# A change to a kernel

A Trainium2 kernel in raw Bass. Each change is traced through the code before it is run; then its result is given, and at the end why.

## The inputs

From the reference program:

~~~python
D_MODEL = 1024
BATCH = 1
SEQ = 512
DEPTH = 2
DEC_BATCH = 8
DEC_SEQ = 8
PAST_LEN = 2048
PAGE_SIZE = 128
N_A = DEPTH // 2
N_B = DEPTH - N_A
CONV_WIDTH = 31
D_FF = 4 * D_MODEL
PLE_DIM = 256
N_HEADS = 8
QK_NOPE = 128
QK_ROPE = 64
V_HEAD = 128
KV_LORA = 512
Q_LORA = 768
ROPE_THETA = 10000.0
Q_BLOCK = 128
EPS = 1e-6
SM_SCALE = (QK_NOPE + QK_ROPE) ** -0.5
kernel_name = 'yoco_conformer_mla_decoder_step'
_drawn_inputs = setup_inputs
def setup_inputs(seed: int = 0) -> dict:
    key = jax.random.key(seed)
    ks = iter(jax.random.split(key, 48))
    def nrm(shape, scale):
        return jax.random.normal(next(ks), shape, jnp.float32) * scale
    def gain(shape):
        return 1.0 + nrm(shape, 0.05)
    n_pages = PAST_LEN // PAGE_SIZE
    n_used = DEC_BATCH * n_pages
    n_phys = n_used + n_used // 4
    page_table = jax.random.permutation(next(ks), n_phys)[:n_used].reshape(DEC_BATCH, n_pages).astype(jnp.int32)
    return {
        'x_prompt': nrm((BATCH, SEQ, D_MODEL), 1.0),
        'x_sample': nrm((DEC_BATCH, DEC_SEQ, D_MODEL), 1.0),
        'state_conv': nrm((N_A, DEC_BATCH, CONV_WIDTH - 1, D_MODEL), 1.0),
        'cache_kv_latent': nrm((n_phys, PAGE_SIZE, KV_LORA), 1.0),
        'cache_k_rope': nrm((n_phys, PAGE_SIZE, QK_ROPE), 1.0),
        'page_table': page_table,
        'p_prompt': nrm((DEPTH, BATCH, SEQ, PLE_DIM), 1.0),
        'p_sample': nrm((DEPTH, DEC_BATCH, DEC_SEQ, PLE_DIM), 1.0),
        'norm_mix_pre': gain((DEPTH, D_MODEL)),
        'norm_mix_post': gain((DEPTH, D_MODEL)),
        'norm_ff_pre': gain((DEPTH, D_MODEL)),
        'norm_ff_post': gain((DEPTH, D_MODEL)),
        'conv_pw1': nrm((N_A, D_MODEL, 2 * D_MODEL), D_MODEL ** -0.5),
        'conv_dw': nrm((N_A, CONV_WIDTH, D_MODEL), CONV_WIDTH ** -0.5),
        'conv_dw_bias': nrm((N_A, D_MODEL), 0.01),
        'conv_ln_g': gain((N_A, D_MODEL)),
        'conv_ln_b': nrm((N_A, D_MODEL), 0.01),
        'conv_pw2': nrm((N_A, D_MODEL, D_MODEL), D_MODEL ** -0.5),
        'kv_in_norm': gain((D_MODEL,)),
        'w_dkv': nrm((D_MODEL, KV_LORA + QK_ROPE), D_MODEL ** -0.5),
        'kv_norm': gain((KV_LORA,)),
        'w_uk': nrm((KV_LORA, N_HEADS, QK_NOPE), KV_LORA ** -0.5),
        'w_uv': nrm((KV_LORA, N_HEADS, V_HEAD), KV_LORA ** -0.5),
        'w_dq': nrm((N_B, D_MODEL, Q_LORA), D_MODEL ** -0.5),
        'q_norm': gain((N_B, Q_LORA)),
        'w_uq': nrm((N_B, Q_LORA, N_HEADS * (QK_NOPE + QK_ROPE)), Q_LORA ** -0.5),
        'w_o': nrm((N_B, N_HEADS * V_HEAD, D_MODEL), (N_HEADS * V_HEAD) ** -0.5),
        'w_up': nrm((DEPTH, D_MODEL, D_FF), D_MODEL ** -0.5),
        'w_down': nrm((DEPTH, D_FF, D_MODEL), D_FF ** -0.5),
        'ple_proj': nrm((DEPTH, PLE_DIM, D_MODEL), PLE_DIM ** -0.5),
        'ple_gate': nrm((DEPTH, D_MODEL, D_MODEL), D_MODEL ** -0.5),
    }
def setup_inputs(seed=0):
    import zlib
    import numpy as np
    out = dict(_drawn_inputs(seed))
    spreads = {}
    factors = {'conv_dw_bias': 2.947, 'conv_ln_b': 6.042}
    for name, (base, spread) in spreads.items():
        noise = np.random.default_rng([zlib.crc32(name.encode()), seed]).standard_normal(out[name].shape)
        drawn = base * np.exp(spread * noise) if base else spread * noise
        out[name] = __import__('jax').numpy.asarray(drawn.astype(out[name].dtype))
    for name, factor in factors.items():
        out[name] = (out[name] * factor).astype(out[name].dtype)
    return out
~~~

## The kernel

This version passes the check below. Parts that the changes do not touch are left out, as marked.

~~~python
from contextlib import ExitStack
import numpy as np
import concourse.bass as bass
from concourse import mybir
F32 = mybir.dt.float32
F32R = mybir.dt.float32r
I32 = mybir.dt.int32
ACT = mybir.ActivationFunctionType
ALU = mybir.AluOpType
AX = mybir.AxisListType
P = 128
D = 1024
# ... lines 13 to 16 left out
NS, TQ = 8, 8
# ... lines 18 to 33 left out
VW = VP + NS * VSQ
class Order:
    def __init__(self, keys):
        self.at = {k: n + 1 for n, k in enumerate(keys)}
    def __call__(self, *key):
        return self.at[key]
# ... lines 40 to 53 left out
LANDED = [16 * sum(PARTS[g % RING:g + 1:RING]) for g in range(len(PARTS))]
# ... lines 55 to 63 left out
SQ = Order([(s, h, m) for s, h in BLOCKS if s != "lm" for m in range(NT[s])])
ACC = Order([(s, h, m) for s, h in BLOCKS for m in range(NT[s])])
SUM = Order(SUMS)
ROOT = Order([(s, h) for s, h in SUMS if s != "lm"])
SCALED_BY_INPUT = ("m0", "m1", "ck", "cq")
ROW = Order([(s, h) for s, h in SUMS if s in SCALED_BY_INPUT])
# ... lines 70 to 72 left out
A = Order([(v, h, m) for v, n in SPLITS for h in range(2) for m in range(n)])
XS = ["y0", "m0", "y1", "m1"]
XU = Order([(s, h, m) for s in XS for h in range(2) for m in range(KT)])
GATE_ORDER = [(h, 2 * s + t) for s in range(4) for h in range(2) for t in range(2)]
XG = Order([(g, h, m) for g in range(2) for h, m in GATE_ORDER])
SC = Order([(s, h, m) for s in ("sw", "y0", "m0", "ck", "cq", "y1", "m1")
# ... lines 79 to 98 left out
def decoder_step(nc, io):
    with ExitStack() as ctx:
        def sb(name, shape, dt=F32):
            return ctx.enter_context(nc.sbuf_tensor(name, shape, dt))
        def sem(name):
            return ctx.enter_context(nc.semaphore(name))
        bank = [ctx.enter_context(nc.psum_tensor(f"bank{i}", [P, 512], F32)) for i in range(8)]
# ... lines 106 to 115 left out
        ident, ones = sb("ident", [P, P]), sb("ones", [P, P])
# ... lines 117 to 120 left out
        S = sb("S", [P, 8064])
# ... lines 122 to 131 left out
        QLAT = S[:, 2880:4928].rearrange("p (c q) -> p c q", c=4)
# ... lines 133 to 137 left out
        OUT, OUTN = S[0:64, 5952:6464], S[0:64, 6464:6976]
# ... lines 139 to 149 left out
        landed = [sem(f"landed{i}") for i in range(RING)]
        hi_done, lo_done, w_used, pe_read_raw = sem("hi_done"), sem("lo_done"), sem("w_used"), sem("pe_read_raw")
        unit_done, bank_free = sem("unit_done"), sem("bank_free")
        consts, ones_set, vecs, x_in, x_stage_in = sem("consts"), sem("ones_set"), sem("vecs"), sem("x_in"), sem("x_stage_in")
        turned, unturned = sem("turned"), sem("unturned")
        sq_done, acc_done, sum_done, root_done, rstd_done = (sem("sq_done"), sem("acc_done"), sem("sum_done"),
                                                             sem("root_done"), sem("rstd_done"))
        row_step = sem("row_step")
        a_hi, a_lo, x_done, sc_done = sem("a_hi"), sem("a_lo"), sem("x_done"), sem("sc_done")
        xg_done, y_out = sem("xg_done"), [sem("y_out0"), sem("y_out1")]
        out_sem = sem("out_sem")
        SG = NS // 2 * (CW - 1)
# ... lines 162 to 166 left out
        conv_step, v_done, gate_sig = sem("conv_step"), sem("v_done"), sem("gate_sig")
        state_done, state_copied = sem("state_done"), sem("state_copied")
        state_out_sem = [sem("state_out0"), sem("state_out1")]
        unturned_v, unturned_a = sem("unturned_v"), sem("unturned_a")
        sw_sig, sw_lin, sw_val = sem("sw_sig"), sem("sw_lin"), sem("sw_val")
        ck_val, b_hi, b_lo = sem("ck_val"), sem("b_hi"), sem("b_lo")
        relu_done, sq_relu, u_hi, u_lo = sem("relu_done"), sem("sq_relu"), sem("u_hi"), sem("u_lo")
        y_zero, p_in, p_turned, p_hi, p_lo = sem("y_zero"), sem("p_in"), sem("p_turned"), sem("p_hi"), sem("p_lo")
        sig_done, gated = sem("sig_done"), sem("gated")
        rope_in, rot_done, rope_step = sem("rope_in"), sem("rot_done"), sem("rope_step")
        kv_turned, kv_staged, kv_out, cs_done = sem("kv_turned"), sem("kv_staged"), sem("kv_out"), sem("cs_done")
        centred = sem("centred")
        def w_at(d):
            return d % WRING
        def unit_end(phase, h):
            last = {"pw1": 2, "pw2": 2, "dkv": 1, "dq": 2, "uq": 2, "wo": 2, "gate0": 2, "gate1": 2,
                    "ple0": 8, "ple1": 8}[phase]
            return UNIT0[phase] + UNITS[phase] - (last if h == 0 else 0)
        def up_n(h, m):
            return 4 * (m // 2) + 2 * h + m % 2
        read_before = {"sw": "pw1", "ff0": "pw2", "kv": "gate0", "mx": "dkv", "cq": "dq", "ff1": "wo"}
        gain_of = {"x0": "mix_pre0", "ff0": "ff_pre0", "g0": None, "kv": "kv_in", "mx": "mix_pre1",
                   "cq": "q_norm", "ff1": "ff_pre1", "g1": None, "sw": None}
        tokens = [(b * P, P) for b in range(4)] + [(TP, TS)]
        SLABS = {n: s for n, s, *_ in PHASES}
# ... lines 192 to 200 stand in the diff
                return x_done, XU(*key)
            if st == "sw":
                return sw_val, KT * h + m + 1
            return (ck_val, 4 * h + m + 1) if st == "ck" else (a_lo, A(*key))
        kvt_done, kvt_used = sem("kvt_done"), sem("kvt_used")
        v_mm, v_used, uk_mm, uk_used, ql_mm, ql_used = (sem("v_mm"), sem("v_used"), sem("uk_mm"), sem("uk_used"),
                                                        sem("ql_mm"), sem("ql_used"))
        s_mm, s_masked, s_max, s_exp, s_rec, p_ready = (sem("s_mm"), sem("s_masked"), sem("s_max"), sem("s_exp"),
                                                        sem("s_rec"), sem("p_ready"))
        pt_mm, pt_used, pv_mm = sem("pt_mm"), sem("pt_used"), sem("pv_mm")
        table_in, page_mm, key_hi, key_lo, score_mm, new_in, q_hi, q_lo = (
            sem("table_in"), sem("page_mm"), sem("key_hi"), sem("key_lo"), sem("score_mm"), sem("new_in"), sem("q_hi"),
            sem("q_lo"))
# ... lines 214 to 219 stand in the diff
        table = sb("table", [1, PAGES], I32)
        block = ctx.enter_context(nc.Block())
        def cache_loads(sp):
            g0 = RAW0["cache"]
            with sp.Fori(0, NS) as i:
                sp.dma_start(table[:], io["page_table"][bass.ds(i, 1), :]).then_inc(table_in, 16)
                sp.wait_ge(table_in, 16)
                sp.sem_clear(table_in)
                for j in range(RING):
                    pages = [sp.value_load(table[0:1, 4 * j + q:4 * j + q + 1], min_val=0,
                                           max_val=io["cache_kv_latent"].shape[0] - 1) for q in range(4)]
                    sp.wait_ge(pe_read_raw, 1 + j + RING * i)
# ... lines 232 to 234 left out
                    for q in range(4):
                        dst = RAW[:, (g0 + j) % RING].rearrange("p (a c) -> p a c", a=1)
                        sp.dma_start(dst[:, :, q * CL:(q + 1) * CL],
                                     io["cache_kv_latent"].rearrange("n p c -> p n c")[:, bass.ds(pages[q], 1)])\
                            .then_inc(landed[(g0 + j) % RING], 16)
                        r = 4 * CL + DR * (q // 2 + 2 * (q % 2))
                        sp.dma_start(dst[:, :, r:r + DR],
                                     io["cache_k_rope"].rearrange("n p c -> p n c")[:, bass.ds(pages[q], 1)])\
                            .then_inc(landed[(g0 + j) % RING], 16)
        @block.sync
        def _(sp):
# ... lines 246 to 252 left out
            def free(g, i=0):
                kind, j = KIND[g - RING]
                if kind == "cache":
                    sp.wait_ge(pe_read_raw, 4 + j + 1)
                    return
                if kind == "kvh":
                    sp.wait_ge(pe_read_raw, j + 1)
# ... lines 260 to 267 left out
            def mlp(layer, phase):
# ... lines 269 to 271 left out
                with sp.Fori(0, NCH) as i:
                    for j in range(RING):
# ... lines 274 to 277 left out
                        if j < 2:
                            sp.dma_start(dst.rearrange("p (c k n) -> p c k n", c=1, k=KT),
                                         up[:, bass.ds(2 * i + j, 1)]).then_inc(landed[g % RING], 16)
                        else:
                            n = (j - 2) * 512
                            sp.dma_start(dst.rearrange("p (c k n) -> p c k n", c=1, k=FC),
                                         down[:, bass.ds(i, 1), :, n:n + 512]).then_inc(landed[g % RING], 16)
# ... lines 285 to 294 left out
            sp.dma_start(ident[:], io["consts"][:, 0:P]).then_inc(consts, 16)
# ... lines 296 to 382 left out
        TOP, NM, ALPHA, PSUMS, SUMQ = (scratch[0:64, 80 + 8 * k:88 + 8 * k] for k in range(5))
        QS = flat["prod"][:, 0:256].rearrange("p (c q) -> p c q", c=4)
        QSR = flat["prod"][:, 256:384].rearrange("p (r q) -> p r q", r=2)
# ... lines 386 to 389 left out
        def col(t, j):
            return t[:, j:j + 1]
# ... lines 392 to 401 left out
        def prev(order, key, back):
            n = order.at[key] - back
            return next((k for k, v in order.at.items() if v == n), None)
        @block.scalar
        def _(act):
# ... lines 407 to 420 left out
            def root_of(st, h):
# ... lines 422 to 430 left out
                nc.scalar.activation(root[:, h, :], src, ACT.Sqrt, bias=eps[:, 0:1], scale=1.0 / (P * NT[st]))\
                    .then_inc(root_done, 1)
            def split(v, h, m, src):
# ... lines 434 to 438 left out
                if g:
                    nc.scalar.activation(half(AH, m, h), src, ACT.Copy, scale=gain(g, m)).then_inc(a_hi, 1)
# ... lines 441 to 443 left out
            for e in range(1, 26, 2):
# ... lines 445 to 449 left out
                elif e < 18:
                    nc.scalar.activation(X[:, (e - 3) // 2, TP:T], src[:, 0:TS], ACT.Copy).then_inc(unturned_a, 1)
                else:
                    nc.scalar.activation(V[:, e - 18, VP:VW].rearrange("p (s c) -> p s c", s=NS)[:, :, 0:CW - 1],
                                         src[:, 0:2 * SG].rearrange("p (s c) -> p s c", s=NS),
# ... lines 455 to 464 left out
            with act.Fori(0, 2) as i:
# ... lines 466 to 484 left out
            for h in range(2):
# ... lines 486 to 489 left out
                for m in range(KT):
# ... lines 491 to 494 left out
                    nc.scalar.activation(prod[:, n % 2, :], scaled[:, SC("sw", h, m) % 2, :], ACT.Sigmoid,
                                         bias=gain("ln_b", m), scale=gain("ln_g", m)).then_inc(sw_sig, 1)
# ... lines 497 to 511 left out
            def mlp(layer):
# ... lines 513 to 515 left out
                with act.Fori(0, NCH) as i:
# ... lines 517 to 608 left out
            for hd in range(NH):
# ... lines 610 to 615 left out
                def exp(qb):
# ... lines 617 to 621 left out
                    nc.scalar.activation(PB[n % 2][:, 0:w], bank[4 + n % 2][:, 0:w], ACT.Exp, scale=SCALE,
                                         bias=tiny[:, c + 1:c + 2], accum_out=tiny[:, c + 2:c + 3]).then_inc(s_exp, 1)
# ... lines 624 to 646 left out
            def key(c, n):
                act.wait_ge(page_mm, c + 1 + 5 * n)
                if c == 0:
                    act.wait_ge(score_mm, n + 1)
                dst, src = (BH[:, c, 0:TP], bank[4 + c][:, 0:TP]) if c < 4 else (BH[:, :, TP:T], rope_bank)
                nc.scalar.activation(dst, src, ACT.Copy).then_inc(key_hi, 1)
            def queries(i):
# ... lines 654 to 656 left out
                nc.scalar.activation(AH[:, 4:6, TP:T], QSR, ACT.Copy).then_inc(q_hi, 1)
            def new_values(i):
                act.wait_ge(new_nat, 2 + i)
                nc.scalar.activation(NEWC, bank[4][0:TQ, 0:CL], ACT.Copy).then_inc(new_nat_c, 1)
            def slab(j, i, last):
                act.wait_ge(sm_step, SM("bias", j) + NSM * i)
                nc.scalar.activation(SP, bank[0][0:64, :], ACT.Exp, scale=SCALE, bias=col(NM, j), accum_out=col(PSUMS, j))\
                    .then_inc(exp_done, 1)
                if j == 0:
                    nc.scalar.activation(PN, SN, ACT.Exp, scale=SCALE, bias=col(NM, 0), accum_out=col(PSUMS, 4))\
                        .then_inc(exp_done, 1)
                else:
# ... lines 669 to 675 stand in the diff
                nc.scalar.activation(SPT, bank[1][:, 0:256].rearrange("p (k q) -> p k q", k=4), ACT.Copy)\
# ... lines 677 to 685 stand in the diff
                if not last:
                    queries(i + 1)
                    new_values(i + 1)
            queries(0)
            for c in range(5):
                key(c, 0)
            new_values(0)
            with act.Fori(0, NS - 1) as i:
                sequence(i, False)
            sequence(NS - 1, True)
            act.wait_ge(lat_out, 1 + NS)
            hi(DENSE0["uv"])
            nc.scalar.activation(BH[:, :, 0:TP], QLAT[:, :, :], ACT.Copy).then_inc(b_hi, 1)
# ... lines 699 to 722 left out
        def _(pool):
# ... lines 724 to 728 left out
            def add(st, h, m, src, own=True):
# ... lines 730 to 739 left out
                else:
                    pool.wait_ge(acc_done, ACC(st, h, m - 1))
                    nc.gpsimd.tensor_tensor(acc[:, h, :], acc[:, h, :], src, ALU.add).then_inc(acc_done, 1)
            def scale(st, h, m, src):
# ... lines 744 to 749 left out
                nc.gpsimd.tensor_tensor(scaled[:, SC(st, h, m) % 2, :], src, R2[:, h, :], ALU.mult).then_inc(sc_done, 1)
# ... lines 751 to 753 left out
            for s, n in ((bank_free, BANKS), (w_used, WRING), (v_done, 3), (u_lo, 2), (key_lo, 5), (score_mm, 1), (new_nat, 1),
                         (lat_out, 1)):
                pool.sem_inc(s, n)
            lo(0)
            for h in range(2):
                for m in range(KT):
                    add("x0", h, m, None)
            pool.wait_ge(unturned_v, 13)
            pool.wait_ge(unturned_a, 13)
            with pool.Fori(0, 2) as i:
                for j in range(4):
                    lo(j + 1, i)
                    vm = V[:, bass.ds(4 * i + j, 1), :]
                    pool.wait_ge(gate_sig, 2 * j + 1 + 8 * i)
                    nc.gpsimd.tensor_tensor(vm[:, 0, CW - 1:CW - 1 + H], scaled[:, 0, :], prod[:, 0, :], ALU.mult)\
                        .then_inc(v_done, 1)
                    pool.wait_ge(gate_sig, 2 * j + 2 + 8 * i)
                    nc.gpsimd.tensor_tensor(vm[:, 0, CW - 1 + H:VP], scaled[:, 1, 0:TP - H], prod[:, 1, 0:TP - H],
                                            ALU.mult).then_inc(v_done, 1)
                    nc.gpsimd.tensor_tensor(
                        vm[:, 0, VP:VW].rearrange("p (s c) -> p s c", s=NS)[:, :, CW - 1:VSQ],
                        scaled[:, 1, TP - H:H].rearrange("p (s c) -> p s c", s=NS),
                        prod[:, 1, TP - H:H].rearrange("p (s c) -> p s c", s=NS), ALU.mult).then_inc(v_done, 1)
            for h in range(2):
                for m in range(KT):
                    pool.wait_ge(conv_step, 2 * CW * (m + 1))
                    add("lm", h, m, half(Y, m, h))
            for h in range(2):
                for m in range(KT):
                    add("lv", h, m, None)
                for m in range(KT):
                    scale("sw", h, m, half(Y, m, h))
# ... lines 786 to 788 left out
            def after_mixer(st, stx):
                for h in range(2):
                    for m in range(KT):
                        add(st, h, m, None)
                    for m in range(KT):
                        scale(st, h, m, half(Y, m, h))
                        if m:
                            add(stx, h, m - 1, None)
                    add(stx, h, KT - 1, None)
                    pool.wait_ge(sc_done, SC(st, h, KT - 1))
                    nc.gpsimd.memset(Y[:, :, h * H:(h + 1) * H], 0.0).then_inc(y_zero, 1)
            def mlp(layer):
                phase = f"mlp{layer}"
                d0, b0 = DENSE0[phase], UP * NCH * layer
                with pool.Fori(0, NCH) as i:
# ... lines 804 to 812 left out
                for h in range(2):
                    for m in range(KT):
                        add(st, h, m, None)
                for h in range(2):
                    for m in range(KT):
                        scale(st, h, m, half(Y, m, h))
# ... lines 819 to 825 left out
            for h in range(2):
                for m in range(KT):
                    add("x2", h, m, None)
            lo_steps("dkv")
            lo_steps("dq")
            for h in range(2):
                for m in range(4):
                    add("ck", h, m, None)
            for h in range(2):
                for m in range(4):
                    scale("ck", h, m, half(CK, m, h))
            for h in range(2):
                for m in range(6):
                    add("cq", h, m, None)
            for h in range(2):
                for m in range(6):
                    scale("cq", h, m, half(Y, m, h))
# ... lines 843 to 851 left out
        def _(dve):
# ... lines 853 to 857 left out
            def lo(v, h, m, src):
                dve.wait_ge(a_hi, A(v, h, m))
                g = gain_of[v]
                if g:
                    nc.vector.scalar_tensor_tensor(out=half(AL, m, h), in0=src, scalar=gain(g, m),
                                                   in1=half(AH, m, h).bitcast(F32), op0=ALU.mult, op1=ALU.subtract)\
# ... lines 864 to 867 left out
            def row(st, h):
                dve.wait_ge(sum_done, SUM(st, h))
                f = R1[:, h, :]
                if st in ("m0", "m1"):
                    link(nc.vector.tensor_tensor(acc[:, h, :], f, f, ALU.mult))
                    f = acc[:, h, :]
                link(nc.vector.tensor_tensor(R2[:, h, :], f, f, ALU.mult))
                nc.vector.tensor_tensor(root[:, h, :], bank[4 + h][:, 0:H], R2[:, h, :], ALU.mult).then_inc(row_step, 1)
            def rstd(st, h):
                dve.wait_ge(root_done, ROOT(st, h))
                if st in SCALED_BY_INPUT:
                    link(nc.vector.reciprocal(root[:, h, :], root[:, h, :]))
                    f = acc[:, h, :] if st in ("m0", "m1") else R1[:, h, :]
                    nc.vector.tensor_tensor(R2[:, h, :], root[:, h, :], f, ALU.mult).then_inc(rstd_done, 1)
                else:
                    r = R1 if st[0] == "x" else R2
                    nc.vector.reciprocal(r[:, h, :], root[:, h, :]).then_inc(rstd_done, 1)
            def update(st, h, post, v):
                for m in range(KT + 1):
                    if m < KT:
                        dve.wait_ge(sc_done, SC(st, h, m))
                        nc.vector.scalar_tensor_tensor(out=half(X, m, h), in0=scaled[:, SC(st, h, m) % 2, :],
                                                       scalar=gain(post, m), in1=half(X, m, h), op0=ALU.mult,
                                                       op1=ALU.add).then_inc(x_done, 1)
# ... lines 892 to 899 left out
            for e in range(0, 26, 2):
# ... lines 901 to 904 left out
                elif e < 18:
                    nc.vector.tensor_copy(X[:, (e - 2) // 2, 0:TP], src[:, 0:TP]).then_inc(unturned_v, 1)
                else:
                    nc.vector.tensor_copy(V[:, e - 18, VP:VW].rearrange("p (s c) -> p s c", s=NS)[:, :, 0:CW - 1],
                                          src[:, 0:2 * SG].rearrange("p (s c) -> p s c", s=NS)).then_inc(unturned_v, 1)
# ... lines 910 to 917 left out
            with dve.Fori(0, 2) as i:
                for j in range(4):
# ... lines 920 to 929 left out
                    gm = gains[:, bass.ds(GCOL["dw_bias"] + 4 * i + j, 1)]
                    wm = taps[:, bass.ds(4 * i + j, 1), :]
                    dve.wait_ge(v_done, 3 * j + 6 + 12 * i)
                    for c in range(CW):
                        for part in range(2):
                            if part == 0:
                                dst, src = ym[:, 0, 0:TP], vm[:, 0, c:c + TP]
                            else:
                                dst = ym[:, 0, TP:T].rearrange("p (s t) -> p s t", s=NS)
                                src = vm[:, 0, VP:VW].rearrange("p (s c) -> p s c", s=NS)[:, :, c:c + TQ]
                            w = wm[:, 0, c:c + 1]
                            if c == 0:
                                nc.vector.tensor_scalar(dst, src, w, gm, ALU.mult, ALU.add).then_inc(conv_step, 1)
                            else:
                                dve.wait_ge(conv_step, 2 * CW * j + 2 * c + part - 1 + 8 * CW * i)
                                nc.vector.scalar_tensor_tensor(out=dst, in0=src, scalar=w, in1=dst, op0=ALU.mult,
                                                               op1=ALU.add).then_inc(conv_step, 1)
            dve.wait_ge(conv_step, 2 * CW * KT)
            for h in range(2):
                dve.wait_ge(sum_done, SUM("lm", h))
                nc.vector.tensor_scalar(R2[:, h, :], bank[4 + h][:, 0:H], 1.0 / D, None, ALU.mult).then_inc(rstd_done, 1)
# ... lines 951 to 955 left out
            for h in range(2):
                rstd("lv", h)
                for m in range(KT + 1):
                    if m < KT:
                        n, k = KT * h + m, SC("sw", h, m) % 2
                        dve.wait_ge(sw_sig, n + 1)
                        nc.vector.tensor_scalar(scaled[:, k, :], scaled[:, k, :], gain("ln_g", m), gain("ln_b", m),
                                                ALU.mult, ALU.add).then_inc(sw_lin, 1)
                        dve.wait_ge(sw_lin, n + 1)
                        nc.vector.tensor_tensor(prod[:, n % 2, :], prod[:, n % 2, :], scaled[:, k, :], ALU.mult)\
# ... lines 966 to 973 left out
            def mlp(layer):
# ... lines 975 to 977 left out
                with dve.Fori(0, NCH) as i:
                    for n in range(UP):
                        dve.wait_ge(relu_done, b0 + n + 1 + UP * i)
                        dve.wait_ge(u_lo, b0 + n + 1 + UP * i)
                        nc.vector.tensor_tensor(prod[:, n % 2, :], scaled[:, n % 2, :], bank[(u0 + n) % BANKS][:, 0:H],
                                                ALU.mult).then_inc(bank_free, 1)
                    for n in range(UP, CHUNK):
# ... lines 985 to 987 left out
                        nc.vector.tensor_tensor(half(Y, m, h), half(Y, m, h), bank[(u0 + n) % BANKS][:, 0:H], ALU.add)\
# ... lines 989 to 1010 left out
                for n, (h, m) in enumerate(GATE_ORDER):
                    u = ug + n
                    dve.wait_ge(sig_done, 16 * layer + n + 1)
                    nc.vector.tensor_tensor(scaled[:, n % 2, :], prod[:, n % 2, :], half(Y, m, h), ALU.mult)\
                        .then_inc(bank_free, 1)
                    dve.wait_ge(bank_free, freed(u))
                    nc.vector.tensor_tensor(half(X, m, h), half(X, m, h), scaled[:, n % 2, :], ALU.add)\
# ... lines 1018 to 1030 left out
            link(nc.vector.tensor_tensor(KR, KR, r1, ALU.mult))
# ... lines 1032 to 1038 left out
            for h in range(2):
                for m in range(4):
                    dve.wait_ge(sc_done, SC("ck", h, m))
                    nc.vector.tensor_scalar(half(CK, m, h), scaled[:, SC("ck", h, m) % 2, :], gain("kv_norm", m), None,
                                            ALU.mult).then_inc(ck_val, 1)
# ... lines 1044 to 1054 left out
            def rotate(n, t):
                dve.wait_ge(rot_done, n + 1)
                for b, c0, c1 in ((6, 0, TP), (7, TP, T)):
                    nc.vector.tensor_tensor(flat["prod"][:, c0:c1], bank[b][:, 0:c1 - c0], SIN[:, c0:c1], ALU.mult)\
                        .then_inc(rope_step, 1)
                nc.vector.tensor_tensor(t, t, COS, ALU.mult).then_inc(rope_step, 1)
                dve.wait_ge(rope_step, 4 * n + 3)
                nc.vector.tensor_tensor(t, t, flat["prod"][:, 0:T], ALU.add).then_inc(rope_step, 1)
# ... lines 1063 to 1073 left out
            for e in range(2):
                for r in range(2):
                    nc.vector.tensor_copy(DUP[:, e, DR * r:DR * r + DR], ident[:, DR * e:DR * e + DR]).then_inc(dup_set, 1)
            dve.wait_ge(qrs_mm, 1)
            nc.vector.tensor_copy(QRS.rearrange("p (s h t) -> p h s t", s=NS, h=NH),
                                  bank[5][:, 0:512].rearrange("p (h s t) -> p h s t", s=NS, h=NH)).then_inc(qrs_c, 1)
            dve.wait_ge(consts, 48)
            dve.wait_ge(kv_out, 32 * 5)
            for hd in range(NH):
# ... lines 1083 to 1091 left out
                nc.vector.tensor_copy(QLAT.rearrange("p c (s h t) -> p c s h t", s=NS, h=NH)[:, :, :, hd, :],
                                      bank[3][:, 0:256].rearrange("p (c s t) -> p c s t", c=4, s=NS))\
                    .then_inc(ql_used, 1)
                def top(qb):
# ... lines 1096 to 1098 left out
                    nc.vector.tensor_tensor(b[:, qb * P:(qb + 1) * P], b[:, qb * P:(qb + 1) * P], cmask, ALU.add)\
# ... lines 1100 to 1103 left out
                    nc.vector.tensor_scalar(tiny[:, c + 1:c + 2], tiny[:, c:c + 1], -SCALE, None, ALU.mult)\
                        .then_inc(s_max, 1)
                def norm(qb):
                    n, c = 4 * hd + qb, 4 * ((4 * hd + qb) % 2)
                    dve.wait_ge(s_exp, n + 1)
                    nc.vector.reciprocal(tiny[:, c + 3:c + 4], tiny[:, c + 2:c + 3]).then_inc(s_rec, 1)
                    dve.wait_ge(s_rec, n + 1)
                    w = (qb + 1) * P
                    nc.vector.tensor_scalar(PB[n % 2][:, 0:w], PB[n % 2][:, 0:w], tiny[:, c + 3:c + 4], None,
                                            ALU.mult).then_inc(p_ready, 1)
                top(0)
                top(1)
                norm(0)
                top(2)
                norm(1)
                top(3)
# ... lines 1120 to 1126 left out
            def gather(i):
                dve.wait_ge(new_nat, i + 1)
                nc.vector.tensor_copy(NK, CS[:, :, bass.ds(TQ * i, TQ)]).then_inc(new_in, 1)
                nc.vector.tensor_copy(NKR, KR[0:DR, bass.ds(TP + TQ * i, TQ)]).then_inc(new_in, 1)
                nc.vector.tensor_copy(QS, QLAT[:, :, bass.ds(64 * i, 64)]).then_inc(new_in, 1)
                for r in range(2):
                    rows = slice(DR * r, DR * r + DR)
                    nc.vector.tensor_copy(QSR[rows, r, :], QRS[rows, bass.ds(64 * i, 64)]).then_inc(new_in, 1)
            def queries(i):
# ... lines 1136 to 1138 left out
                nc.vector.tensor_tensor(AL[:, 4:6, TP:T], QSR, AH[:, 4:6, TP:T].bitcast(F32), ALU.subtract)\
                    .then_inc(q_lo, 1)
            def key(c, n):
                dve.wait_ge(key_hi, c + 1 + 5 * n)
                dst, part, src = (BL[:, c, 0:TP], BH[:, c, 0:TP], bank[4 + c][:, 0:TP]) if c < 4 else \
                    (BL[:, :, TP:T], BH[:, :, TP:T], rope_bank)
                nc.vector.tensor_tensor(dst, src, part.bitcast(F32), ALU.subtract).then_inc(key_lo, 1)
            def step(ins):
                ins.then_inc(sm_step, 1)
            def new_top(i):
                dve.wait_ge(new_mm, 1 + i)
# ... lines 1150 to 1156 stand in the diff
                step(nc.vector.tensor_reduce(col(TOP, j), bank[0][0:64, :], AX.X, ALU.max))
                dve.wait_ge(sm_step, SM("top", j) + NSM * i)
                if j == 0:
# ... lines 1160 to 1165 stand in the diff
                    if j == 3:
                        queries(i + 1)
# ... lines 1168 to 1203 stand in the diff
            for hd in range(NH):
                dve.wait_ge(a_hi, A("o", 1, hd))
                nc.vector.tensor_tensor(AL[:, hd, TP:T], bank[hd % 4][:, 0:TS], AH[:, hd, TP:T].bitcast(F32),
                                        ALU.subtract).then_inc(a_lo, 1)
            after_mixer("wo", "y1", "mix_post1", "ff1", "x3")
            mlp(1)
            for b, (t0, n) in enumerate(tokens):
                dve.wait_ge(y_turned, 2 * b + 2)
                if b >= 2:
                    dve.wait_ge(y_out[b % 2], 16 * (b // 2))
# ... lines 1214 to 1216 left out
        def _(pe):
            def three(out, wsl, hl, first, last, kslices):
                (wh, wl), (xh, xl) = wsl, hl
                nc.tensor.matmul(out, wh, xh, start=first, stop=False)
                nc.tensor.matmul(out, wh, xl, start=False, stop=False)
                return nc.tensor.matmul(out, wl, xh, start=False, stop=last)
# ... lines 1223 to 1247 left out
            def product(phase, kt, n, tiles, v, slabs=None, src=None):
                u = UNIT0[phase]
                for j in range(SLABS[phase]):
# ... lines 1251 to 1268 left out
                    pe.sem_inc(w_used, 1)
# ... lines 1270 to 1272 left out
            for e in range(26):
# ... lines 1274 to 1277 left out
                if e == 0:
                    ins = nc.tensor.transpose(dst[:, 0:NG], flat["prod"][0:NG, 0:P], ident[0:NG, 0:NG])
                elif e == 1:
                    for m in range(KT):
                        ins = nc.tensor.transpose(dst[:, m * CW:(m + 1) * CW], taps_stage[0:CW, m * P:(m + 1) * P],
                                                  ident[0:CW, 0:CW])
                elif e < 18:
                    m = (e - 2) // 2
                    if e % 2 == 0:
                        for b in range(4):
                            ins = nc.tensor.transpose(dst[:, b * P:(b + 1) * P],
                                                      yflat[:, b * D + m * P:b * D + (m + 1) * P], ident[:, :])
                    else:
                        ins = nc.tensor.transpose(dst[:, 0:TS], x_stage[0:TS, m * P:(m + 1) * P], ident[0:TS, 0:TS])
                else:
                    m = e - 18
                    for g in range(2):
                        ins = nc.tensor.transpose(dst[:, g * SG:(g + 1) * SG], state_stage[0:SG, g, m * P:(m + 1) * P],
                                                  ident[0:SG, 0:SG])
# ... lines 1297 to 1300 left out
            with pe.Fori(0, 2) as i:
                for j in range(4):
# ... lines 1303 to 1314 left out
                    pe.sem_inc(w_used, 1)
            pe.wait_ge(rstd_done, RSTD("x0", 1))
            for e, (m, g) in enumerate(STATES):
# ... lines 1318 to 1320 left out
                for q in range(4):
# ... lines 1322 to 1326 left out
                    ins = nc.tensor.transpose(bank[4 + e % 4][0:CW - 1, q * P:(q + 1) * P], rows, ident[:, :])
# ... lines 1328 to 1335 left out
            def mlp(layer):
                phase = f"mlp{layer}"
                d0, u0, b0 = DENSE0[phase], UNIT0[phase], UP * NCH * layer
                with pe.Fori(0, NCH) as i:
                    n = 0
                    for j in range(4):
# ... lines 1342 to 1360 left out
                        pe.sem_inc(w_used, 1)
# ... lines 1362 to 1364 left out
                for e in range(4):
# ... lines 1366 to 1368 left out
                    if part == 0:
                        for b in range(4):
                            ins = nc.tensor.transpose(bank[6][:, b * P:(b + 1) * P], p_stage[:, b, kt * P:(kt + 1) * P],
                                                      ident[:, :])
                    else:
                        ins = nc.tensor.transpose(bank[7][:, 0:TS], p_stage[0:TS, 4, kt * P:(kt + 1) * P],
                                                  ident[0:TS, 0:TS])
# ... lines 1376 to 1398 left out
            for j in range(6):
# ... lines 1400 to 1412 left out
                pe.sem_inc(w_used, 1)
                if j < 5:
# ... lines 1415 to 1419 left out
                    for c in range(4):
                        nc.tensor.transpose(bank[4][0:n, c * P:(c + 1) * P], CK[:, c, t0:t0 + n], ident[:, :])
                    nc.tensor.transpose(bank[5][0:n, 0:DR], KR[0:DR, t0:t0 + n], ident[0:DR, 0:DR])\
# ... lines 1423 to 1435 left out
            for hd in range(NH):
# ... lines 1437 to 1458 left out
                if e == 1:
                    pe.wait_ge(v_mm, hd + 1)
                    pe.sem_inc(w_used, 1)
                for k in range(4):
                    a = k * 256 + e * P
                    ins = nc.tensor.transpose(bank[2][:, k * P:(k + 1) * P], slot[:, a:a + P], ident[:, :])
                ins.then_inc(uk_mm, 1)
                if e == 1:
                    pe.wait_ge(uk_mm, hd + 1)
                    pe.sem_inc(pe_read_raw, 1)
# ... lines 1469 to 1483 left out
                def turn(qb):
# ... lines 1485 to 1488 left out
                    for k in range(qb + 1):
                        ins = nc.tensor.transpose(bank[6][:, k * P:(k + 1) * P], PB[n % 2][:, k * P:(k + 1) * P],
                                                  ident[:, :])
# ... lines 1492 to 1512 left out
            def page_slab(j, c):
                src = RAW[:, (g0 + j) % RING]
                if c < 4:
                    for q in range(4):
                        ins = nc.tensor.transpose(bank[4 + c][:, q * P:(q + 1) * P],
                                                  src[:, q * CL + c * P:q * CL + (c + 1) * P], ident[:, :])
                else:
                    for q in range(2):
                        a = 4 * CL + q * P
                        ins = nc.tensor.transpose(bank[3][:, q * P:(q + 1) * P], src[:, a:a + P], ident[:, :])
                ins.then_inc(page_mm, 1)
            def keys(j, i, cs):
                if 0 in cs:
# ... lines 1526 to 1532 stand in the diff
                    page_slab(j, c)
            def new_keys(i):
                pe.wait_ge(new_in, 5 + 5 * i)
                pe.wait_ge(key_lo, 10 + 20 * i)
                dst = bank[3][0:64, 256:264]
                for c in range(4):
                    nc.tensor.matmul(dst, QS[:, c, :], NK[:, c, :], start=c == 0, stop=False)
                nc.tensor.matmul(dst, QSR[0:DR, 0, :], NKR, start=False, stop=True).then_inc(new_mm, 1)
                for c in range(4):
                    ins = nc.tensor.transpose(bank[4][0:TQ, c * P:(c + 1) * P], NK[:, c, :], ident[:, :])
# ... lines 1543 to 1555 left out
            def turn(j, i):
                pe.wait_ge(exp_done, (2 if j == 0 else 2 * j + 1) + 8 * i)
                pe.sem_inc(seen, 1)
                for k in range(4):
                    ins = nc.tensor.transpose(bank[1][:, k * 64:(k + 1) * 64], SP[:, k * P:(k + 1) * P],
                                              ident[0:64, 0:64])
                if j == 0:
                    ins = nc.tensor.transpose(bank[1][0:TQ, 256:320], PN, ident[0:64, 0:64])
                ins.then_inc(spt_mm, 1)
            def values(j, i):
                pe.wait_ge(spt_c, (j + 2 if j else 2) + 5 * i)
# ... lines 1567 to 1604 stand in the diff
                if hd % 4 == 0:
                    slab_ready(d)
                if hd >= 4:
                    pe.wait_ge(a_lo, A("o", 1, hd - 4))
                for k in range(4):
                    a = k * 512 + (hd % 4) * P
                    rhs = [t[:, k, 0:TP].rearrange("p (s h t) -> p s h t", s=NS, h=NH)[:, :, hd, :] for t in (BH, BL)]
                    ins = three(bank[hd % 4][:, 0:TS].rearrange("p (s t) -> p s t", s=NS),
                                (WH[:, d % WRING, a:a + P], WL[:, d % WRING, a:a + P]), rhs, k == 0, k == 3, None)
                ins.then_inc(uv_mm, 1)
                if hd % 4 == 3:
                    pe.wait_ge(uv_mm, hd + 1)
                    pe.sem_inc(w_used, 1)
# ... lines 1618 to 1623 left out
            for b, (t0, n) in enumerate(tokens):
                for q in range(2):
                    if b >= 2:
                        pe.wait_ge(y_copied_v if q else y_copied_a, b - 1)
                    for m in range(4):
                        ins = nc.tensor.transpose(bank[4 + 2 * (b % 2) + q][0:n, m * P:(m + 1) * P],
                                                  X[:, 4 * q + m, t0:t0 + n], ident[:, :])
# ... lines 1631 to 1635 left out
_OUTS = [("y_prompt", (1, TP, D)), ("y_sample", (NS, TQ, D)), ("new_conv_prompt", (1, 1, CW - 1, D)),
         ("new_conv_sample", (1, NS, CW - 1, D)), ("new_kv_prompt", (1, TP, CL)), ("new_kr_prompt", (1, TP, DR)),
         ("new_kv_sample", (NS, TQ, CL)), ("new_kr_sample", (NS, TQ, DR))]
def shape_constants():
# ... lines 1640 to 1646 left out
    pos = np.concatenate([np.arange(TP), np.tile(PAGES * PAGE + np.arange(TQ), NS)]).astype(np.float32)
# ... lines 1648 to 1671 left out
~~~

## The check

Each version is built for the chip and then run in the instruction-level simulator with its race detector on. The run must end, and the outputs must be finite and agree with the reference within bounds. A version can fail by a data race, a semaphore race, a deadlock, NaN or inf, wrong values, a read of memory that it has not written, or a refusal by the build. The simulator fills memory that was never written with NaN and refuses most reads of bytes that still belong to an earlier tile.

## Change 1, to the kernel above

~~~diff
--- before.py
+++ after.py
@@ -192,9 +192,9 @@
         KR_STEP = 7
         STATES = [(m, g) for m in range(KT) for g in range(2)] + [(None, 0), (None, 1)]
         NORM_OF = {"sw": "lv"}
-        SM = Order([("mask",), ("new_top",)] + [(w, j) for j in range(4) for w in ("top", "bias", "sum", "out")]
-                   + [("recip",), ("scale",)])
+        SM = Order([("mask",), ("new_top",)] + [(w, j) for j in range(4) for w in ("top", "bias", "sum")])
         NSM = len(SM.at)
+        OUTS = 6
         def scaled_read(key):
             st, h, m = key
             if st in ("y0", "m0", "y1", "m1"):
@@ -214,6 +214,7 @@
         new_mm, new_nat, new_nat_c, sm_step, exp_done, spt_mm, spt_c, out_mm, lat_out = (
             sem("new_mm"), sem("new_nat"), sem("new_nat_c"), sem("sm_step"), sem("exp_done"), sem("spt_mm"),
             sem("spt_c"), sem("out_mm"), sem("lat_out"))
+        out_done = sem("out_done")
         dve_step, dup_set, seen, qsr_zero = sem("dve_step"), sem("dup_set"), sem("seen"), sem("qsr_zero")
         qrs_mm, qrs_c, uv_mm, y_turned, y_copied_v, y_copied_a = (sem("qrs_mm"), sem("qrs_c"), sem("uv_mm"),
                                                                   sem("y_turned"), sem("y_copied_v"), sem("y_copied_a"))
@@ -669,7 +670,7 @@
                     nc.scalar.activation(col(ALPHA, j), col(NM, j - 1), ACT.Exp, scale=-1.0, bias=col(NM, j))\
                         .then_inc(exp_done, 1)
                 if not last:
-                    for c in range(3):
+                    for c in range(5):
                         key(c, j + 1 + 4 * i)
                 act.wait_ge(spt_mm, j + 1 + 4 * i)
                 act.wait_ge(pe_read_raw, 4 + j + 4 * i)
@@ -677,9 +678,6 @@
                     .then_inc(spt_c, 1)
                 if j == 0:
                     nc.scalar.activation(NPT, bank[1][0:TQ, 256:320], ACT.Copy).then_inc(spt_c, 1)
-                if not last:
-                    for c in range(3, 5):
-                        key(c, j + 1 + 4 * i)
             def sequence(i, last):
                 for j in range(4):
                     slab(j, i, last and j == 3)
@@ -1150,7 +1148,11 @@
                 step(nc.vector.tensor_tensor(SN, bank[3][0:64, 256:264], nmask, ALU.add))
                 dve.wait_ge(sm_step, SM("mask") + NSM * i)
                 step(nc.vector.tensor_reduce(col(TOP, 4), SN, AX.X, ALU.max))
-            def slab(j, i, last):
+            def keep(i):
+                dve.wait_ge(out_mm, 1 + i)
+                nc.vector.tensor_copy(QLAT[:, :, bass.ds(64 * i, 64)],
+                                      bank[7][:, 0:256].rearrange("p (c q) -> p c q", c=4)).then_inc(lat_out, 1)
+            def slab(j, i, first, last):
                 if j == 3 and not last:
                     gather(i + 1)
                 dve.wait_ge(score_mm, j + 2 + 4 * i)
@@ -1160,6 +1162,8 @@
                     step(nc.vector.tensor_scalar(col(NM, 0), col(TOP, 0), col(TOP, 4), -SCALE, ALU.max, ALU.mult))
                 else:
                     step(nc.vector.tensor_scalar(col(NM, j), col(TOP, j), -SCALE, col(NM, j - 1), ALU.mult, ALU.min))
+                if j == 1 and not first:
+                    keep(i - 1)
                 if not last:
                     for c in range(5):
                         key(c, j + 1 + 4 * i)
@@ -1168,36 +1172,43 @@
                 dve.wait_ge(exp_done, 2 * j + 2 + 8 * i)
                 if j == 0:
                     step(nc.vector.tensor_tensor(col(SUMQ, 0), col(PSUMS, 0), col(PSUMS, 4), ALU.add))
-                    dve.wait_ge(pe_read_raw, 5 + j + 4 * i)
-                    step(nc.vector.tensor_copy(OUT, bank[2][0:64, :]))
                 else:
                     step(nc.vector.tensor_scalar(col(SUMQ, j), col(SUMQ, j - 1), col(ALPHA, j), col(PSUMS, j),
                                                  ALU.mult, ALU.add))
-                    dve.wait_ge(pe_read_raw, 5 + j + 4 * i)
-                    dve.wait_ge(sm_step, SM("sum", j) + NSM * i)
-                    step(nc.vector.scalar_tensor_tensor(out=OUT, in0=OUT, scalar=col(ALPHA, j), in1=bank[2][0:64, :],
-                                                        op0=ALU.mult, op1=ALU.add))
-            def sequence(i, last):
+            def gain_output(j, i):
+                dve.wait_ge(pe_read_raw, 5 + j + 4 * i)
+                if j == 0:
+                    nc.vector.tensor_copy(OUT, bank[2][0:64, :]).then_inc(out_done, 1)
+                else:
+                    dve.wait_ge(out_done, j + OUTS * i)
+                    nc.vector.scalar_tensor_tensor(out=OUT, in0=OUT, scalar=col(ALPHA, j), in1=bank[2][0:64, :],
+                                                   op0=ALU.mult, op1=ALU.add).then_inc(out_done, 1)
+            def finish(i):
+                gain_output(3, i)
+                dve.wait_ge(out_done, 4 + OUTS * i)
+                nc.vector.reciprocal(col(SUMQ, 4), col(SUMQ, 3)).then_inc(out_done, 1)
+                dve.wait_ge(out_done, 5 + OUTS * i)
+                nc.vector.tensor_scalar(OUTN, OUT, col(SUMQ, 4), None, ALU.mult).then_inc(out_done, 1)
+            def sequence(i, first, last):
                 for j in range(4):
-                    slab(j, i, last and j == 3)
-                step(nc.vector.reciprocal(col(SUMQ, 4), col(SUMQ, 3)))
-                dve.wait_ge(sm_step, SM("recip") + NSM * i)
-                step(nc.vector.tensor_scalar(OUTN, OUT, col(SUMQ, 4), None, ALU.mult))
+                    slab(j, i, first, last and j == 3)
+                    if j:
+                        gain_output(j - 1, i)
+                    elif not first:
+                        finish(i - 1)
                 if not last:
                     new_top(i + 1)
-                dve.wait_ge(out_mm, 1 + i)
-                nc.vector.tensor_copy(QLAT[:, :, bass.ds(64 * i, 64)],
-                                      bank[6][:, 0:256].rearrange("p (c q) -> p c q", c=4)).then_inc(lat_out, 1)
-            nc.vector.memset(QSR, 0.0).then_inc(qsr_zero, 1)
-            dve.wait_ge(qsr_zero, 1)
             gather(0)
             queries(0)
             for c in range(5):
                 key(c, 0)
             new_top(0)
-            with dve.Fori(0, NS - 1) as i:
-                sequence(i, False)
-            sequence(NS - 1, True)
+            sequence(0, True, False)
+            with dve.Fori(1, NS - 1) as i:
+                sequence(i, False, False)
+            sequence(NS - 1, False, True)
+            finish(NS - 1)
+            keep(NS - 1)
             dve.wait_ge(b_hi, 9)
             nc.vector.tensor_tensor(BL[:, :, 0:TP], QLAT[:, :, :], BH[:, :, 0:TP].bitcast(F32), ALU.subtract)\
                 .then_inc(b_lo, 1)
@@ -1526,7 +1537,7 @@
                     pe.wait_ge(landed[(g0 + j) % RING], LANDED[g0 + j] + 128 * i)
                 for c in cs:
                     pe.wait_ge(key_lo, c + 1 + 5 * j + 20 * i)
-                    if j == 1 and c == 2:
+                    if j == 2 and c == 3:
                         pe.wait_ge(lat_out, 1 + i)
                     if j == 1 and c == 0:
                         pe.wait_ge(new_nat_c, 1 + i)
@@ -1567,38 +1578,43 @@
                 dst = bank[2][0:64, 0:512]
                 if j == 0:
                     pe.wait_ge(new_nat_c, 1 + i)
-                    pe.wait_ge(sm_step, SM("new_top") + NSM * i)
                     nc.tensor.matmul(dst, NPT, NEWC, start=True, stop=False)
                 else:
-                    pe.wait_ge(sm_step, SM("out", j - 1) + NSM * i)
+                    pe.wait_ge(out_done, j + OUTS * i)
                 src = RAW[:, (g0 + j) % RING]
                 for k in range(4):
                     ins = nc.tensor.matmul(dst, SPT[:, k, :], src[:, k * CL:(k + 1) * CL], start=j > 0 and k == 0,
                                            stop=k == 3)
                 ins.then_inc(pe_read_raw, 1)
-            def sequence(i, last):
+            def give(i):
+                pe.wait_ge(out_done, OUTS + OUTS * i)
+                pe.sem_inc(seen, 1)
+                for c in range(4):
+                    ins = nc.tensor.transpose(bank[7][:, c * 64:(c + 1) * 64], OUTN[:, c * P:(c + 1) * P],
+                                              ident[0:64, 0:64])
+                ins.then_inc(out_mm, 1)
+            def sequence(i, first, last):
                 for j in range(4):
                     scores(j, i)
-                    nj, ni = (j + 1, i) if j < 3 else (0, i + 1)
+                    if j == 1 and not first:
+                        give(i - 1)
                     if not (last and j == 3):
-                        keys(nj, ni, range(3))
+                        keys(*((j + 1, i) if j < 3 else (0, i + 1)), range(5))
+                    if j:
+                        values(j - 1, i)
+                    elif not first:
+                        values(3, i - 1)
                     turn(j, i)
-                    if not (last and j == 3):
-                        keys(nj, ni, range(3, 5))
-                    values(j, i)
                 if not last:
                     new_keys(i + 1)
-                pe.wait_ge(sm_step, SM("scale") + NSM * i)
-                pe.sem_inc(seen, 1)
-                for c in range(4):
-                    ins = nc.tensor.transpose(bank[6][:, c * 64:(c + 1) * 64], OUTN[:, c * P:(c + 1) * P],
-                                              ident[0:64, 0:64])
-                ins.then_inc(out_mm, 1)
             keys(0, 0, range(5))
             new_keys(0)
-            with pe.Fori(0, NS - 1) as i:
-                sequence(i, False)
-            sequence(NS - 1, True)
+            sequence(0, True, False)
+            with pe.Fori(1, NS - 1) as i:
+                sequence(i, False, False)
+            sequence(NS - 1, False, True)
+            values(3, NS - 1)
+            give(NS - 1)
             pe.wait_ge(b_lo, 9)
             for hd in range(NH):
                 d = DENSE0["uv"] + hd // 4
~~~

### Trace

1. Hunks in the diff's order.
   - `SM` loses the `out`, `recip` and `scale` keys, so `NSM` goes from 20 to 14. `OUTS = 6` is added.
   - A semaphore `out_done` is added.
   - ACT `slab`: all five `key` calls now precede the `spt_mm` wait (BH, banks 3 to 7, `key_hi`).
   - DVE: `keep` reads bank 7 instead of bank 6, writes QLAT and increments `lat_out`. It runs inside slab 1 of the next sequence.
   - DVE: `gain_output` and `finish` take over OUT, OUTN and SUMQ column 4 under `out_done`. They run one slab late.
   - DVE: the memset of QSR and its `qsr_zero` wait are removed. Sequence 0 is peeled, and the loop runs over 1..6.
   - PE `keys`: the `lat_out` wait moves from (j 1, c 2) to (j 2, c 3).
   - PE: `values` waits on `out_done`, `give` writes bank 7, and the order becomes scores, give, keys, values of the slab before, turn.

2. `sm_step` numbering. `mask` is 1, `new_top` is 2, then `top`, `bias` and `sum` per slab take 3 to 14. Each sequence issues mask and max in `new_top`, then top, bias and sum four times, so 2 + 12 = 14 = `NSM`. `new_top(i+1)` follows slab 3 and carries 14(i+1)+1 and +2. The numbering matches the program order.

3. `out_done` numbering. Per sequence there are `gain_output` 0..3 (1 to 4), the reciprocal (5) and the OUTN product (6). For j ≥ 1 `gain_output(j)` waits for `j + 6i`. `finish` waits for 4 and 5, and `give` for 6 + 6i. At i = 1, `finish(0)` comes before `gain_output(0,1)`, so value 7 belongs to the new sequence. All increments come from DVE in one order. This closes.

4. Can the new PE order deadlock? First trip, i = 0: scores(0), keys(1), turn(0), then scores(1), keys(2), values(0), turn(1). ACT slab 0 takes keys(1) and then waits on `spt_mm` 1 from turn(0), which PE issues after keys(1). ACT slab 1 waits `pe_read_raw` 5, which values(0) supplies before turn(1). values(1) at slab 2 waits `out_done` 1. DVE issues it after slab 1, whose keys(2) were issued by PE at slab 1. No cycle.

5. Middle trip, i = 3, slab 0: PE runs scores(0,3), keys(1,3), values(3,2), turn(0,3). values(3,2) waits `out_done` 3 + 12, that is `gain_output(2,2)`, placed after slab 3 of sequence 2. DVE `finish(2)` follows slab 0 and needs `pe_read_raw` 16 from values(3,2). At slab 1 `give(2)` waits 18, which `finish(2)` supplies before DVE's slab 1. `keep(2)` then waits `out_mm` 3 and precedes the keys(2,3) subtraction. Last trip, i = 7: after the four slabs PE runs values(3,7) and `give(7)`, while DVE runs `finish(7)` and `keep(7)`. `lat_out` reaches 1 + 8, which ACT awaits. No hang is visible.

6. Bank 7: does `give` collide with page transposes? Its last previous writer is c = 3 of keys(1,i), read by ACT `key` and DVE `key`. `give(i-1)` waits for `out_done`, which `finish(i-1)` raises after DVE's slab 0 has handled `key(c, 1 + 4i)` for all five c, each behind the matching `key_hi`. The next writer is keys(2,i), c = 3, which waits `lat_out` 1 + i; the pool's initial 1 plus `keep(0..i-1)` gives exactly that. The bank is ordered on both sides.

7. Bank 2: `values(0,i)` has no `out_done` wait of its own. For i ≥ 1 it sits after `give(i-1)` on PE, which waited for `out_done` 6i, so `gain_output(3,i-1)` has read the bank. Later slabs wait for the preceding `gain_output`. This closes. OUTN is read by `give(i-1)`, and its next write in `finish(i)` lies after `keep(i-1)`'s `out_mm` wait.

8. SP, SPT and RAW. ACT's SP rewrite in slab j+1 follows its `spt_mm` wait for turn(j). SPT is rewritten only after `pe_read_raw` 4 + j + 4i, that is values(j-1). keys(0,i+1) at slab 3 uses the slot that values(0,i) released at slab 1, two slabs earlier. No overlap.

9. SUMQ column 3 and ALPHA. `finish(i-1)` runs after slab 0 of i, whose `SM("top", 0) + 14i` wait covers sum 3 of the earlier sequence. In the tail, `finish(7)` waits `out_done` 4 + 42, raised by an instruction later on the same DVE; the Trainium skill calls that queue strict FIFO and says an engine-attached increment fires on completion. ALPHA j is read before ACT writes it again a sequence later.

10. The removed `nc.vector.memset(QSR, 0.0)`. QSR is `flat["prod"][:, 256:384]` as 128 partitions × 2 × 64. `gather` writes `QSR[rows, r, :]` with rows 0..63 for r = 0 and 64..127 for r = 1. Which instruction now writes rows 64..127 of r = 0 and rows 0..63 of r = 1? No printed line zeroes them, and no added line does. `qsr_zero` remains declared, with its increment and wait both gone.

11. Are those bytes read? ACT `queries` copies the whole of QSR into `AH[:, 4:6, TP:T]`, and DVE subtracts the whole for AL. The score matmuls are in lines left out. The layout shows the use, however: the rope transposes in `page_slab` place 128 columns on 128 partitions, page q in the lower half and page q + 2 in the upper (`r = 4 * CL + DR * (q // 2 + 2 * (q % 2))`). Two zero-padded query columns r pick one half each. Had the matmul sliced partitions, a separate r dimension and full-height copies would have no purpose.

12. What do the off-diagonal blocks hold? `rotate` wrote `flat["prod"][:, c0:c1]` over columns 0 to T, all 128 partitions, with bank × SIN, so the blocks were written and are finite. Whether left-out lines overwrite part of prod afterwards is not visible, but the memset stood directly before `gather(0)`, and nothing printed gives zeros. So neither NaN nor an unwritten read is expected. DVE order and the `new_in` chain also make a race there unlikely.

13. Consequence: each cached key's score gains stale block · the rope key of the partner page. If the values are unit-size over 64 rows, with SCALE near 0.072, logits shift by a few tenths. `new_keys` uses only `QSR[0:DR, 0, :]` and stays right. The softmax over the 2048 cached positions is changed in all eight sequences, since `gather` never touches those blocks. `y_sample` is then off.

14. Ranking: the re-pipelining of keys, values and outputs closes at every printed wait. The lost zeroing of QSR is met on every schedule and yields finite wrong attention scores. The one reservation is the unprinted score matmul. The forecast is wrong values.

Verdict before the run: it gives wrong values (chance of passing: 6 in 100).

### Result

The version failed with a data race.

~~~text
PsumBankConflict: PSUM bank conflict (core 0): PE WRITE(bank3) and the earlier DVE READ(bank3) both use PSUM bank 3, partitions 0-31, and nothing orders them: the earlier instruction is DVE instruction #1320 and engine PE is only synchronized with DVE instructions through #1319.
Prior Instruction I-8509 : DVE TensorTensor wait:S[new_mm]>=1 out=[dt.float32@acc_set+64:[[576, 64], [1, 8]]] in=[dt.float32@bank3_set+256:[[512, 64], [1, 8]], dt.float32@R2_set+128:[[576, 64], [1, 8]]] op=AluOpType.add  update:S[sm_step]++1
Current Instruction I-13755 :  PE Matmult wait:S[key_lo]>=10 out=[dt.float32@bank3_set:[[512, 128], [1, 128]]] in=[dt.float32@ident_set:[[128, 128], [1, 128]], dt.float32@RAW_set+6656:[[9216, 128], [1, 128]]] start_tensor_calc=True stop_tensor_calc=True is_transpose=True tile_size=(128, 128) tile_position=(0, 0) 
~~~

## Trying a fix

The earlier access is DVE instruction #1320, the mask add of `new_top(0)`: it waits `new_mm` 1, reads bank 3 and raises `sm_step`. The later one is PE's rope transpose in `keys(1, 0)`, c = 4; its `key_lo` 4 + 1 + 5 = 10 counts the pool's 5 and `key(0..4, 0)`, all before `new_top(0)`. Formerly c = 4 followed `turn(0)`, whose `exp_done` wait covered the read; `range(5)` before `turn` lost that. PE must wait for mask `SM("mask") + NSM * i` at j 1, c 4: later than `new_keys(i)`, and only where bank 3 is rewritten. A second slip, from steps 10 to 13: no printed line now zeroes QSR's off-diagonal blocks, which the score matmuls likely use. The memset and its wait return.

~~~diff
--- before.py
+++ after.py
@@ -1199,4 +1199,6 @@
                 if not last:
                     new_top(i + 1)
+            nc.vector.memset(QSR, 0.0).then_inc(qsr_zero, 1)
+            dve.wait_ge(qsr_zero, 1)
             gather(0)
             queries(0)
@@ -1540,4 +1542,6 @@
                     if j == 2 and c == 3:
                         pe.wait_ge(lat_out, 1 + i)
+                    if j == 1 and c == 4:
+                        pe.wait_ge(sm_step, SM("mask") + NSM * i)
                     if j == 1 and c == 0:
                         pe.wait_ge(new_nat_c, 1 + i)
~~~

The mask add of sequence i is number 1 + 14i of `sm_step`, so the new wait orders its bank 3 read before the rope transposes. DVE issues it before slab 0 of that sequence and needs only `new_keys(i)`, already issued by PE, so no cycle arises. The memset stands where the passing kernel had it. The remaining risk is a dependence in left-out lines that the new order broke; the printed banks and counts close, so a pass is likely. Chance of passing: 84 in 100.

The patched version passed the check.

The run confirms that the patch cures the bank 3 fault and keeps the new slab order; the patched version was not run on a chip. It does not show that the memset was needed: that hunk rests on a guess at the left-out score matmul, was not tested alone and takes back a removal. "only where bank 3 is rewritten" is inexact: c = 4 rewrites it at each j, and j 1 comes first after the read.

## Why change 1 failed

The columns are disjoint, 256:264 for the mask add against 0:256 for the rope pages; the rule goes by bank and 32-partition quadrant. The Trainium skill's PSUM page says that the chip does not arbitrate a bank and quadrant, and that an overlap raises `PSUM_COLLISION` and spoils reads. On hardware the add can read wrong data when the two overlap in time. Before the change, ACT's wait on `SM("bias", 0)` ahead of its exponent carried the order through `turn(0)`.

The trace in hindsight. No step checked who reads bank 3; step 1 only names it within "banks 3 to 7". It recorded the order "scores, give, keys, values of the slab before, turn" but listed no wait that c = 3 and 4 lose by passing ahead of `turn`. Steps 6 and 7 checked only banks 7 and 2. Step 14's "closes at every printed wait" was false, since nothing ordered the mask add's read of bank 3 before the rope transposes.

The printed code showed it: `new_keys` puts its result in `bank[3][0:64, 256:264]`, `page_slab` writes `bank[3]` at c = 4, and the neighbouring `if j == 1 and c == 0:` guards bank 4 only.

The forecast of wrong values missed the kind of failure. Step 10 rightly saw the memset go, but the use in step 11 and the shift in step 13 rest on an unprinted matmul, and neither run bears them out. A matmul confined to matching halves, as `QSR[0:DR, 0, :]` is in `new_keys`, would not need the zeros. The patched version restores the memset, so its pass does not decide the question.

To carry over. When a pipelining change moves PSUM writes ahead of a block that waits, list the reads and writes by other engines of each bank, in the same quadrants and at any columns, which that block's wait ordered directly or through another engine, and find what orders each one now.
